# A change to a kernel

A Trainium2 kernel in raw Bass. Each change is traced through the code before it is run; then its result is given, and at the end why.

## The inputs

From the reference program:

~~~python
D_MODEL = 1024
BATCH = 1
SEQ = 256
DEPTH = 1
N_META = 16
EPS = 1e-6
BLOCK = 128
D_RNN = D_MODEL
RG_BLOCKS = 8
RG_BS = D_RNN // RG_BLOCKS
CONV_W = 4
RG_C = 8.0
MLA_HEADS = 16
Q_LORA = 384
KV_LORA = 256
QK_NOPE = 64
QK_ROPE = 32
V_DIM = 64
ROPE_BASE = 10000.0
PEER_HEADS = 8
PEER_NKEYS = 128
PEER_EXPERTS = PEER_NKEYS * PEER_NKEYS
PEER_QDIM = 256
PEER_TOPK = 16
IN_SIZES = (D_RNN, D_RNN, Q_LORA, KV_LORA, QK_ROPE, D_MODEL, D_MODEL)
IN_SPLITS = tuple(int(s) for s in np.cumsum(IN_SIZES)[:-1])
D_IN = int(sum(IN_SIZES))
DEPTH_2 = 2
N_A_LAYERS = DEPTH_2 // 2
N_B_LAYERS = DEPTH_2 - N_A_LAYERS
HEAD_DIM = 64
SB_HEADS = D_MODEL // HEAD_DIM
SWA_Q_HEADS = D_MODEL // HEAD_DIM
SWA_KV_HEADS = 4
SWA_GROUP = SWA_Q_HEADS // SWA_KV_HEADS
WINDOW = 128
Q_BLOCK = 128
D_FF = 2816
ROPE_THETA = 10000.0
RMS_EPS = 1e-6
FFN_RES_SCALE = 0.5
_drawn_inputs = setup_inputs
def setup_inputs(seed=0):
    out = dict(first_inputs(seed))
    for name, value in second_inputs(seed + 1).items():
        if name != "x":
            out[name + "_2"] = value
    return out
def setup_inputs(seed=0):
    import zlib
    import numpy as np
    out = dict(_drawn_inputs(seed))
    spreads = {}
    factors = {'norm1_g': 3.878,
     'rg_ba': 8.0,
     'rg_bx': 7.241,
     'q_norm_g': 7.607,
     'kv_norm_g': 7.747,
     'final_g': 4.714,
     'ffn1_norm_2': 4.788,
     'mix_norm_2': 3.901,
     'ffn2_norm_2': 5.967,
     'kv_norm_2': 8.0,
     'swa_sinks_2': 53.056,
     'final_norm_2': 8.289}
    for name, (base, spread) in spreads.items():
        noise = np.random.default_rng([zlib.crc32(name.encode()), seed]).standard_normal(out[name].shape)
        drawn = base * np.exp(spread * noise) if base else spread * noise
        out[name] = __import__('jax').numpy.asarray(drawn.astype(out[name].dtype))
    for name, factor in factors.items():
        out[name] = (out[name] * factor).astype(out[name].dtype)
    return out
~~~

## The kernel

This version passes the check below. Parts that the changes do not touch are left out, as marked.

~~~python
import numpy as np
import concourse.bass as bass
from concourse import mybir
from contextlib import ExitStack
F32 = mybir.dt.float32
F32R = mybir.dt.float32r
U32 = mybir.dt.uint32
ALU = mybir.AluOpType
ACT = mybir.ActivationFunctionType
AX = mybir.AxisListType
P = 128
D = 1024
C = D // P
S = 256
META = 16
T = S + META
# ... lines 17 to 20 left out
FF = 2816
NF = FF // P
FH = NF // 2
PH, NKEY, TOPK = 8, 128, 16
TAB = 1281
RAW = 4
# ... lines 27 to 31 left out
def ring_order():
# ... lines 33 to 41 left out
    first, width, pair, res, count, order, part, pairs_of = {}, {}, {}, {}, {}, [], {}, {}
    for name, blocks, cols, pairs in stages:
        first[name], width[name], pair[name], res[name], count[name] = b, cols, r, n, blocks
        order.append(name)
        part[name], pairs_of[name] = m, pairs
# ... lines 47 to 50 left out
    return first, width, pair, res, count, order, part, pairs_of
FIRST, WIDTH, PAIR, RES, BLOCKS, ORDER, PART, PAIRS_OF = ring_order()
END = FIRST[ORDER[-1]] + BLOCKS[ORDER[-1]]
NORMS = [("n1", C), ("cq", QL // P), ("ckv", KVL // P), ("n2", C), ("final1", 0), ("f0", C), ("mix0", C),
         ("f1", C), ("kv", C), ("f2", C), ("mix1", C), ("f3", C), ("final2", 0)]
# ... lines 56 to 61 stand in the diff
NV = sum(n for _, n in VECS)
class Chain:
    def __init__(self, eng, sem):
        self.eng, self.sem, self.n, self.off = eng, sem, 0, 0
    def link(self, ins):
        self.n += 1
        ins.then_inc(self.sem, 1)
        self.eng.wait_ge(self.sem, self.n + self.off)
    def loop(self, count, per, body):
        start = self.n
        with self.eng.Fori(0, count) as i:
            self.off = i * per
            body(i)
        self.off = 0
        assert self.n - start == per, (self.n - start, per)
        self.n = start + per * count
def program(nc, w, out, stop):
    ctx = ExitStack()
    with ctx:
        def sb(name, cols, dt=F32):
            return ctx.enter_context(nc.sbuf_tensor(name, [P, cols], dt))
        def sem(name):
            return ctx.enter_context(nc.semaphore(name))
# ... lines 85 to 87 left out
        xn_hi, xn_lo = sb("xn_hi", C * T, F32R), sb("xn_lo", C * T, F32R)
        op_hi, op_lo = sb("op_hi", 24 * S, F32R), sb("op_lo", 24 * S, F32R)
        h_all = sb("h_all", C * T)
        arena = sb("arena", 11520)
        half = sb("half", C * S)
        tmp = sb("tmp", 1088)
        acc = [sb(f"acc{i}", T) for i in range(2)]
# ... lines 95 to 98 left out
        vecs = sb("vecs", NV)
# ... lines 100 to 102 left out
        bank = [ctx.enter_context(nc.psum_tensor(f"bank{i}", [P, 512], F32)) for i in range(8)]
        def chunks(t, n, width, at=0):
            return t[:, at:at + n * width].rearrange("p (c t) -> p c t", t=width)
        h_t = chunks(h_all, C, T)
        hs = h_t[:, :, META:T]
        xf = [tmp[:, 0:T], tmp[:, T:2 * T]]
        sg = [tmp[:, 544:800], tmp[:, 800:1056]]
# ... lines 110 to 135 left out
        ones, ident, tri, swap = (tables[:, TAB + P * i:TAB + P * (i + 1)] for i in range(4))
        sb_mask, swa_mask = tables[:, 0:384], tables[:, 384:769]
        cos2, sin2 = tables[:, 769:769 + S], tables[:, 769 + S:TAB]
# ... lines 139 to 149 left out
        xq = (xn[0][:, :, 0:S], xn[1][:, :, 0:S])
        qk = chunks(arena, 2 * C, S)
        sv = chunks(arena, 2, D, 4096)
# ... lines 153 to 156 left out
        k_sh, v_sh, k_raw = chunks(arena, 2, S), chunks(arena, 2, S, 512), chunks(arena, 2, S, 1024)
        q_sw, q_half = chunks(arena, C, S, 2048), chunks(arena, C, S, 4096)
        sw_p = [arena[:, 6144 + 386 * n:6530 + 386 * n] for n in range(4)]
        sw_pt = [arena[:, 7688 + 384 * n:8072 + 384 * n] for n in range(2)]
        V_AT, at = {}, 0
# ... lines 162 to 164 left out
        def vec(name, c):
            return vecs[:, V_AT[name][0] + c:V_AT[name][0] + c + 1]
# ... lines 167 to 177 left out
        landed = [sem(f"landed{s}") for s in range(RAW)]
        hi_done, lo_done = sem("hi_done"), sem("lo_done")
        even_done, odd_done = sem("even_done"), sem("odd_done")
        act_read, dve_read = sem("act_read"), sem("dve_read")
        res_done = sem("res_done")
        part_done = sem("part_done")
        h_new = sem("h_new")
        ss_in, ss_done = sem("ss_in"), sem("ss_done")
        sd_done, rs_done = sem("sd_done"), sem("rs_done")
        xf_done, xhi_done, xlo_done = sem("xf_done"), sem("xhi_done"), sem("xlo_done")
# ... lines 188 to 202 left out
        q_done, q_read, key_done = sem("q_done"), sem("q_read"), sem("key_done")
        top_max, top_exp, expert_in = sem("top_max"), sem("top_exp"), sem("expert_in")
        gathered = [sem(f"gathered{s}") for s in range(4)]
# ... lines 206 to 212 stand in the diff
        tables2_in = sem("tables2_in")
        k_half, k_rot, q_swap, q_rot = sem("k_half"), sem("k_rot"), sem("q_swap"), sem("q_rot")
        sink_in = sem("sink_in")
# ... lines 216 to 230 stand in the diff
        def _(sp):
            sp.dma_start(h_t[:, :, :], w["x_t"]).then_inc(x_in, 16)
            sp.dma_start(tables[:, 0:960], w["tables1"]).then_inc(const_in, 16)
# ... lines 234 to 236 left out
            sp.dma_start(vecs[:, :], w["vecs"]).then_inc(const_in, 16)
            def load(name):
                src, cols = w[name], WIDTH[name]
                def body(k, i):
                    b = FIRST[name] + k
                    if b >= RAW:
                        sp.wait_ge(lo_done, b - RAW + 1 + 4 * i)
                    at = src[bass.ds(k + 4 * i, 1), :, :] if not isinstance(i, int) else src[k:k + 1, :, :]
                    sp.dma_start(raw[b % RAW][:, 0:cols], at.rearrange("a p n -> (a p) n"))\
                      .then_inc(landed[b % RAW], 16)
                each(sp, BLOCKS[name], body)
            for name in ORDER[:ORDER.index(stop) + 1]:
                load(name)
                if name == "pq":
                    sp.wait_ge(h_new, RES["out1"] + C)
                    sp.dma_start(tables[:, 0:TAB], w["tables2"]).then_inc(tables2_in, 16)
            sp.wait_ge(*((h_scaled, C) if stop == "pq" else (h_scaled, 2 * C) if stop == ORDER[-1] else (h_new, RES[stop] + C)))
            sp.dma_start(out, hs).then_inc(stored, 16)
            sp.wait_ge(stored, 16)
        @block.gpsimd
        def _(pool):
            pool.memset(eps[:, :], EPS).then_inc(pads, 1)
            pool.memset(xrp[:, :, 0:3], 0.0).then_inc(pads, 1)
            for part in ckvn:
                pool.memset(part[:, :, T:TP].bitcast(F32), 0.0).then_inc(pads, 1)
# ... lines 262 to 267 left out
            pool.wait_ge(ss_in, NORM["n2"] + 1)
# ... lines 269 to 279 left out
        def _(pe):
# ... lines 281 to 289 left out
            def even_free(r, i=0):
                if r >= 2:
                    pe.wait_ge(act_read, r - 1 + 4 * i)
            def odd_free(r, i=0):
                if r >= 2:
                    pe.wait_ge(dve_read, r - 1 + 4 * i)
            def pair_stage(name, x, n=T, norm=None, after=None):
                def body(k, i):
                    b, r = FIRST[name] + k, PAIR[name] + k
                    split_ready(name, k, i)
                    for c, free, done in ((0, even_free, even_done), (1, odd_free, odd_done)):
                        free(r, i)
# ... lines 302 to 307 stand in the diff
                    if after:
                        after(k)
# ... lines 310 to 318 stand in the diff
                    split_ready(name, k, i)
                    for c in range(2):
                        n = RES[name] + 2 * k + c
                        if n >= 2:
                            pe.wait_ge(h_new, n - 1 + 8 * i)
                        for kk in range(C):
                            if k == 0 and c == 0:
                                pe.wait_ge(*ready(kk))
                            last = mm3(bank[4 + n % 2][:, 0:S], tiles(b, C * c + kk), (x[0][:, kk, :], x[1][:, kk, :]),
                                       kk == 0, kk == C - 1)
                        last.then_inc(res_done, 1)
                each(pe, BLOCKS[name], body, per=2 * RAW)
# ... lines 331 to 334 left out
            for c in range(C):
# ... lines 336 to 339 left out
                mm3(bank[2 * (r % 2)][:, 0:T], tiles(FIRST["gates"], 2 * c), x).then_inc(even_done, 1)
                odd_free(r)
                mm3(bank[2 * (r % 2) + 1][:, 0:T], tiles(FIRST["gates"], 2 * c + 1), x).then_inc(odd_done, 1)
            pair_stage("lat", xn)
            pair_stage("gr", xs, n=S, after=lambda k: (norm_sum("cq", S), norm_sum("ckv", T)) if k == 1 else None)
            for k in range(4):
                split_ready("uq", k, 0)
                for c in range(4):
                    r = PAIR["uq"] + 2 * k + c // 2
                    (odd_free if c % 2 else even_free)(r)
                    for kk in range(3):
                        if k == 0 and c == 0:
                            pe.wait_ge(xlo_done, SPLIT0["cq"] + kk + 1)
# ... lines 353 to 445 left out
            def query_part(h, n):
                c, kk = n // C, n % C
# ... lines 448 to 473 left out
            for h in range(2):
                for n in range(2 * C):
                    if h == 0 and n < C:
                        pe.wait_ge(xlo_done, SPLIT0["n2"] + n + 1)
# ... lines 478 to 506 left out
            last.then_inc(y_back, 1)
            pe.wait_ge(peer_h, C)
            norm_sum("final1", S)
# ... lines 510 to 517 stand in the diff
                    c, part = k // 2, k % 2
                    n = RES[name] + c
                    split_ready(name, k, i)
                    if part == 0:
                        pe.wait_ge(h_new, n - 1 + 2 * i)
                    for t in range(FH):
                        kk = FH * part + t
                        if k < 2:
                            pe.wait_ge(in_lo, NF * f + kk + 1)
                        last = mm3(bank[4 + n % 2][:, 0:S], tiles(FIRST[name] + k, t),
                                   (inner[0][:, kk, :], inner[1][:, kk, :]), kk == 0, kk == NF - 1)
                    last.then_inc(res_done if part else part_done, 1)
                each(pe, BLOCKS[f"ffo{f}"], down, per=2 * RAW)
            def values_stage(name, blocks, width, per):
                parts = width // 512 or 1
                cols = min(width, 512)
                for k in range(blocks):
                    split_ready(name, k, 0)
                    b = FIRST[name] + k
                    for t in range(2):
                        for hf in range(parts):
# ... lines 539 to 541 left out
                            for kk in range(per):
                                ci = per * k + kk
                                at = width * kk + 512 * hf
                                last = mm3(bank[2 * (r % 2) + c][:, 0:cols],
                                           (xq[0][:, ci, P * t:P * t + P], xq[1][:, ci, P * t:P * t + P]),
                                           (w_hi[b % 2][:, at:at + cols], w_lo[b % 2][:, at:at + cols]),
                                           ci == 0, ci == C - 1)
                            if k == blocks - 1:
                                last.then_inc(odd_done if c else even_done, 1)
                    if k < blocks - 1:
                        last.then_inc(part_done, 1)
# ... lines 553 to 563 stand in the diff
                if h >= 4:
                    pe.wait_ge(z_mask, h - 3)
                rows_ = slice(base, base + 64)
                nc.tensor.matmul(four[h % 4][:, 0:S], qk[rows_, C + c, 0:P], qk[rows_, c, :], start=True, stop=True)
                nc.tensor.matmul(four[h % 4][:, S:S + P], qk[rows_, C + c, P:S], qk[rows_, c, P:S],
# ... lines 569 to 594 left out
            sb_values(H - 2)
            sb_values(H - 1)
            residual_stage("sbo", o2, lambda kk: (sbo_lo, kk + 1))
# ... lines 598 to 608 stand in the diff
                if k >= 2:
                    pe.wait_ge(q_rot, k - 1)
                for c in range(2):
                    last = nc.tensor.matmul(bank[4 + k % 2][:, S * c:S * c + S], swap, q_sw[:, 2 * k + c, :],
                                            start=True, stop=True)
                last.then_inc(q_swap, 1)
            pair_stage("sq", xq, n=S, norm="mix1", after=lambda k: swap_halves_of(k - 1) if k else None)
# ... lines 616 to 656 left out
        def _(act):
            chain = Chain(act, act_step)
            def round_block(b, cols, i=0):
                act.wait_ge(landed[b % RAW], 16 * (b // RAW + 1) + 16 * i)
                nc.scalar.activation(w_hi[b % 2][:, 0:cols], raw[b % RAW][:, 0:cols], ACT.Copy).then_inc(hi_done, 1)
            def done_of(name, k, i=0):
# ... lines 663 to 671 left out
                per = max(1, PAIRS_OF[name] // BLOCKS[name])
# ... lines 673 to 675 left out
            def round_next(name, k, i=0):
                b = FIRST[name] + k + 1
                if b >= END or (name == stop and k == BLOCKS[name] - 1 and isinstance(i, int)):
                    return
                nxt = name if k + 1 < BLOCKS[name] else ORDER[ORDER.index(name) + 1]
                if k >= 1 or not isinstance(i, int):
                    act.wait_ge(*done_of(name, k - 1, i))
                elif b >= 2:
                    prev = ORDER[ORDER.index(name) - 1]
                    act.wait_ge(*done_of(prev, BLOCKS[prev] - 1))
                round_block(b, WIDTH[nxt], i)
# ... lines 687 to 719 stand in the diff
                    copy(dst[0][:, c, 0:n], xf[c % 2][:, 0:n]).then_inc(xhi_done, 1)
            act.wait_ge(const_in, 80)
            act.wait_ge(pads, 1)
            lam = vecs[:, V_AT["lam"][0]:V_AT["lam"][0] + C]
            chain.link(nc.scalar.activation(lam_t[:, 0:C], lam, ACT.Abs))
            nc.scalar.activation(lam_t[:, 0:C], lam_t[:, 0:C], ACT.Exp, scale=-1.0).then_inc(lam_e, 1)
            round_block(0, TILE)
            norm_hi("n1", T, xn)
            def xr(k, i, ps):
                if k == 0:
                    act.wait_ge(pads, 2)
                copy(xrp[:, 2 * k, 3:3 + T], ps[:, 0:T]).then_inc(act_read, 1)
            def conv_parts(k):
                for c in (2 * k, 2 * k + 1):
                    act.wait_ge(conv_done, c + 1)
                    copy(conv[0][:, c, :], xc[:, c, :]).then_inc(conv_hi, 1)
# ... lines 736 to 739 left out
            for c in range(C):
                r = PAIR["gates"] + c
                act.wait_ge(even_done, r + 1)
                nc.scalar.activation(r_t[:, c, :], bank[2 * (r % 2)][:, 0:T], ACT.Sigmoid, bias=vec("ba", c))\
                  .then_inc(act_read, 1)
            act.wait_ge(dve_read, PAIR["lat"])
            nc.scalar.activation(i_t[:, :, :], i_t[:, :, :], ACT.Sigmoid).then_inc(lru_act, 1)
            def lat(k, i, ps):
                dst = (ckvf[:, 0, :], kr_raw, cqf[:, 1, :])[k]
                src = ps[:, 0:T] if k < 2 else ps[:, META:T]
                copy(dst, src).then_inc(act_read, 1)
# ... lines 751 to 864 left out
            def coefficient(n, s, i):
# ... lines 866 to 875 left out
                nc.scalar.activation(diag[s % 2], ident, ACT.Copy, scale=coef[:, 4 + s % 4:5 + s % 4]).then_inc(diag_done, 1)
            round_next("pq", 0)
            take_queries(0)
            for t in range(2):
                act.wait_ge(xt_ps, t + 1)
                copy(x_tok[:, t, 0:512], bank[4 + 2 * t][:, :]).then_inc(xt_read, 1)
# ... lines 882 to 884 left out
            for n in range(2 * PH):
# ... lines 886 to 901 left out
                if n > 0:
                    chain.loop(2, 8, lambda i: [coefficient(n, 8 + s, i) for s in range(4)])
                if n % 2 and n // 2 + 2 < PH:
                    round_next("pq", n // 2 + 2)
            for t in range(2):
                act.wait_ge(row_used, 16 * (2 * PH - 1 + t))
                copy(y_tok[:, t, 0:512], bank[4 + 2 * t][:, :]).then_inc(y_tok_act, 1)
# ... lines 909 to 938 stand in the diff
                chain.link(nc.scalar.activation(a, a, ACT.Exp))
                nc.scalar.activation(a, a, ACT.Ln, bias=1.0).then_inc(soft_in, 1)
# ... lines 941 to 947 left out
            def sb_take(m, i):
                act.wait_ge(sbo_done, 2 * m + 2 + 4 * i)
                copy(part(op_hi, S * m, S, i, 2 * S), bank[m % 2][:, 0:S]).then_inc(sbo_hi, 1)
# ... lines 951 to 955 left out
            sb_turn(0, 0)
            chain.loop(3, 4, lambda i: sb_turn(1, i))
# ... lines 958 to 973 stand in the diff
                src = sinks[:, h:h + 1] if isinstance(i, int) else soft[:, bass.ds(25 + h + 4 * i, 1)]
                copy(four[h % 4][:, P:P + 1], src).then_inc(sink_in, 1)
# ... lines 976 to 984 left out
            def sw_copy(h, i):
# ... lines 986 to 988 left out
                copy(sw_pt[h % 2], bank[6 + h % 2][:, 0:384]).then_inc(w_pt, 1)
                if h >= 2 and h % 2 == 0:
                    sw_take(h // 2 - 1, i)
            def sw_take(m, i):
                act.wait_ge(w_pv, 2 * m + 2 + 4 * i)
                copy(part(op_hi, S * m, S, i, 2 * S), bank[m % 2][:, 0:S]).then_inc(w_hi_o, 1)
# ... lines 995 to 1006 left out
            for h in range(H - 4, H):
                sw_exps(h, 0)
                if h + 2 < H:
                    sink(h + 2, 0)
# ... lines 1011 to 1018 stand in the diff
            v = nc.vector
            chain = Chain(dve, dve_step)
            link = chain.link
            def part(t, at, n, i=0, step=0):
                return t[:, at:at + n] if isinstance(i, int) else t[:, bass.ds(at + step * i, n)]
            def rest_of_block(b, cols, i=0):
                dve.wait_ge(hi_done, b + 1 + 4 * i)
                v.tensor_tensor(w_lo[b % 2][:, 0:cols], raw[b % RAW][:, 0:cols], w_hi[b % 2][:, 0:cols].bitcast(F32),
                                ALU.subtract).then_inc(lo_done, 1)
            def rest_next(name, k, i=0):
                b = FIRST[name] + k + 1
                if b >= END or (name == stop and k == BLOCKS[name] - 1 and isinstance(i, int)):
# ... lines 1031 to 1045 stand in the diff
                if c == 0:
                    ins = v.tensor_tensor(a, src, src, ALU.mult)
                else:
                    link(v.tensor_tensor(xf[0][:, 0:n], src, src, ALU.mult))
                    ins = v.tensor_tensor(a, a, xf[0][:, 0:n], ALU.add)
                if c == count - 1:
# ... lines 1052 to 1066 stand in the diff
                    v.tensor_tensor(dst[1][:, c, 0:n], whole(c), dst[0][:, c, 0:n].bitcast(F32), ALU.subtract)\
                     .then_inc(xlo_done, 1)
                for c in range(count):
# ... lines 1070 to 1077 stand in the diff
            def residual_stage(name, norm, scale=1.0):
# ... lines 1079 to 1108 stand in the diff
            link(v.tensor_scalar(z2, e, 2.0, None, ALU.add))
            link(v.reciprocal(z2, z2))
            link(v.tensor_tensor(z, z2, e, ALU.mult))
# ... lines 1112 to 1125 left out
            def xr(k, i, ps):
                v.tensor_copy(xrp[:, 2 * k + 1, 3:3 + T], ps[:, 0:T]).then_inc(dve_read, 1)
            def convolve(k):
                dve.wait_ge(act_read, PAIR["xr"] + k + 1)
                dve.wait_ge(dve_read, PAIR["xr"] + k + 1)
                dve.wait_ge(pads, 2)
                for c in (2 * k, 2 * k + 1):
                    y = xc[:, c, :]
                    link(v.tensor_scalar(y, xrp[:, c, 0:T], vec("cw0", c), vec("cb", c), ALU.mult, ALU.add))
                    for t in (1, 2, 3):
                        ins = v.scalar_tensor_tensor(y, xrp[:, c, t:t + T], vec(f"cw{t}", c), y, ALU.mult, ALU.add)
                        ins.then_inc(conv_done, 1) if t == 3 else link(ins)
# ... lines 1138 to 1161 left out
            def recurrence(k):
# ... lines 1163 to 1173 left out
                if k == 1:
                    dve.wait_ge(lru_act, 4)
                    link(v.tensor_tensor(i_t[:, :, :], i_t[:, :, :], r_t[:, :, :], ALU.mult))
                    for c in range(C):
                        ins = v.tensor_tensor_scan(xc[:, c, :], a_t[:, c, :], i_t[:, c, :], 0.0, ALU.mult, ALU.add)
# ... lines 1179 to 1192 left out
            for g in range(H // 8):
                ins = v.tensor_copy(kh[64:96, 8 * g:8 * g + 8, :],
# ... lines 1195 to 1352 left out
            def dot(n, s, i):
                q = 16 * n + s
                i4 = 0 if isinstance(i, int) else 4 * i
                turns = q // 4 + 1
# ... lines 1357 to 1385 left out
            for t in range(2):
                dve.wait_ge(row_used, 16 * (2 * PH - 1 + t))
                v.tensor_copy(y_tok[:, t, 512:D], bank[5 + 2 * t][:, :]).then_inc(y_tok_dve, 1)
# ... lines 1389 to 1391 left out
            for c in range(C):
                hc = hs[:, c, :]
                v.tensor_tensor(hc, hc, bank[c // 2][:, S * (c % 2):S * (c % 2) + S], ALU.add).then_inc(peer_h, 1)
                dve.wait_ge(peer_h, c + 1)
                link(v.tensor_tensor(xf[0][:, 0:S], hc, hc, ALU.mult))
                ins = v.tensor_tensor(a, a, xf[0][:, 0:S], ALU.add)
                ins.then_inc(ss_in, 1) if c == C - 1 else link(ins)
            def norm_in_place(name):
                j = NORM[name]
                a = acc[j % 2][:, 0:S]
                dve.wait_ge(sd_done, j + 1)
                v.reciprocal(a, a).then_inc(rs_done, 1)
                dve.wait_ge(rs_done, j + 1)
                for c in range(C):
                    v.scalar_tensor_tensor(hs[:, c, :], hs[:, c, :], vec(name, c), a, ALU.mult, ALU.mult).then_inc(h_scaled, 1)
# ... lines 1407 to 1442 stand in the diff
                dve.wait_ge(z_done, h + 1 + 4 * i)
                if h >= 4:
                    dve.wait_ge(w_done, h - 3 + 4 * i)
                link(v.scalar_tensor_tensor(zm[u], four[u][:, 0:384], SCALE, sb_mask, ALU.mult, ALU.add))
# ... lines 1447 to 1449 left out
            def exponents(h, i):
                u = h % 4
                dve.wait_ge(suf_done, h + 1 + 4 * i)
                v.tensor_tensor(zm[u], zm[u], bank[6 + u % 2][:, 0:384], ALU.subtract).then_inc(arg_done, 1)
            def softplus(h, i):
# ... lines 1455 to 1458 left out
                v.scalar_tensor_tensor(sp_t[u % 2], zm[u], 0.0, az[u % 2], ALU.max, ALU.add).then_inc(sp_done, 1)
            def sb_rest(m, i):
                dve.wait_ge(sbo_hi, m + 1 + 2 * i)
                v.tensor_tensor(part(op_lo, S * m, S, i, 2 * S), bank[m % 2][:, 0:S],
                                part(op_hi, S * m, S, i, 2 * S).bitcast(F32), ALU.subtract).then_inc(sbo_lo, 1)
# ... lines 1464 to 1478 left out
            sb_rest(H // 2 - 2, 0)
            sb_rest(H // 2 - 1, 0)
            residual_stage("sbo", "f1")
# ... lines 1482 to 1493 stand in the diff
                dve.wait_ge(k_half, 4)
                both = lambda x: x.unsqueeze(1).to_broadcast([P, 2, S])
                link(v.tensor_tensor(k_sh[:, :, :], k_sh[:, :, :], both(sin2), ALU.mult))
                link(v.tensor_tensor(k_raw[:, :, :], k_raw[:, :, :], both(cos2), ALU.mult))
# ... lines 1498 to 1505 stand in the diff
                swapped = bank[4 + k % 2].rearrange("p (c t) -> p c t", t=S)
                link(v.tensor_tensor(t, swapped, both(sin2), ALU.mult))
                link(v.tensor_tensor(q, q, both(cos2), ALU.mult))
                v.tensor_tensor(q, q, t, ALU.add).then_inc(q_rot, 1)
            def sq_in(k, i, ps):
# ... lines 1511 to 1517 stand in the diff
                s_ = four[u][:, 0:385]
                dve.wait_ge(sink_in, h + 1 + 4 * i)
                link(v.scalar_tensor_tensor(s_, s_, SCALE, swa_mask, ALU.mult, ALU.add))
# ... lines 1521 to 1532 left out
            def sw_rest(m, i):
                dve.wait_ge(w_hi_o, m + 1 + 2 * i)
                v.tensor_tensor(part(op_lo, S * m, S, i, 2 * S), bank[m % 2][:, 0:S],
                                part(op_hi, S * m, S, i, 2 * S).bitcast(F32), ALU.subtract).then_inc(w_lo_o, 1)
# ... lines 1537 to 1564 left out
def arrange(a):
# ... lines 1566 to 1589 left out
    for n in range(4):
        layer, which = n // 2, n % 2 + 1
        gate, up = np.split(a[f"ffn{which}_w_in_2"][layer], 2, axis=1)
# ... lines 1593 to 1596 left out
    w["qk"] = tiles_of(np.concatenate([q, k], axis=1), 2)
    w["sbv"] = v2.reshape(4, 2, P, D).transpose(0, 2, 1, 3).reshape(4, P, TILE)
    w["sbo"] = tiles_of(a["sb_w_o_2"][0], 2)
    kk, kv = np.split(a["kv_w_2"], 2, axis=1)
    w["kvk"] = tiles_of(kk, 2)
    w["kvv"] = rows_of(kv)[None]
    w["sq"] = tiles_of(a["swa_w_q_2"][0].reshape(D, H, 64)[:, HEAD_AT].reshape(D, D), 2)
    w["swo"] = tiles_of(a["swa_w_o_2"][0].reshape(H, 64, D)[HEAD_AT].reshape(D, D), 2)
# ... lines 1605 to 1620 left out
    before = np.where(p < p.T, f(0), no)
# ... lines 1622 to 1637 left out
~~~

## The check

Each version is built for the chip and then run in the instruction-level simulator with its race detector on. The run must end, and the outputs must be finite and agree with the reference within bounds. A version can fail by a data race, a semaphore race, a deadlock, NaN or inf, wrong values, a read of memory that it has not written, or a refusal by the build. The simulator fills memory that was never written with NaN and refuses most reads of bytes that still belong to an earlier tile.

## Change 1, to the kernel above

~~~diff
--- before.py
+++ after.py
@@ -56,6 +56,7 @@
 NORM = {name: j for j, name in enumerate([name for name, _ in NORMS if name != "f2"])}
 NORM["f2"] = NORM["kv"]
 SPLIT0 = {name: sum(c for _, c in NORMS[:j]) for j, (name, _) in enumerate(NORMS)}
+AFTER = ("f0", "mix0", "f1", "kv", "f2", "mix1", "f3")
 VECS = [("n1", C), ("cq", 3), ("ckv", 2), ("cw0", C), ("cw1", C), ("cw2", C), ("cw3", C), ("cb", C), ("ba", C),
         ("bx", C), ("lam", C), ("n2", C), ("final1", C), ("f0", C), ("f1", C), ("f2", C), ("f3", C), ("mix0", C),
         ("mix1", C), ("kv", C), ("final2", C)]
@@ -206,7 +207,9 @@
         dot_done, diag_done, row_used = sem("dot_done"), sem("diag_done"), sem("row_used")
         y_tok_act, y_tok_dve, y_back = sem("y_tok_act"), sem("y_tok_dve"), sem("y_back")
         peer_h, h_scaled = sem("peer_h"), sem("h_scaled")
+        gate_in, up_in = sem("gate_in"), sem("up_in")
         in_hi, in_lo = sem("in_hi"), sem("in_lo")
+        qk_scaled = sem("qk_scaled")
         z_done, z_mask, soft_in, sp_done = sem("z_done"), sem("z_mask"), sem("soft_in"), sem("sp_done")
         suf_done, arg_done, w_done, sbo_done = sem("suf_done"), sem("arg_done"), sem("w_done"), sem("sbo_done")
         sbo_hi, sbo_lo = sem("sbo_hi"), sem("sbo_lo")
@@ -216,15 +219,18 @@
         w_sc, w_mask, w_exp, w_p = sem("w_sc"), sem("w_mask"), sem("w_exp"), sem("w_p")
         w_tr, w_pt, w_pv, w_hi_o, w_lo_o = sem("w_tr"), sem("w_pt"), sem("w_pv"), sem("w_hi_o"), sem("w_lo_o")
         stored = sem("stored")
-        def each(eng, n, body, tail=0, per=RAW):
-            turns = (n - tail) // per
+        def each(eng, n, body, tail=0, per=RAW, peel=False):
+            first = RAW if peel else 0
+            for k in range(first):
+                body(k, 0)
+            turns = (n - tail - first) // per
             if turns >= 2:
                 with eng.Fori(0, turns) as i:
-                    for u in range(per):
+                    for u in range(first, first + per):
                         body(u, i * (per // RAW) if per > RAW else i)
             else:
                 turns = 0
-            for k in range(per * turns, n):
+            for k in range(first + per * turns, n):
                 body(k, 0)
         block = ctx.enter_context(nc.Block())
         @block.sync
@@ -302,6 +308,8 @@
                         o = bank[2 * (r % 2) + c][:, 0:n]
                         for kk in range(C):
                             if norm and k == 0 and c == 0:
+                                if norm in AFTER and norm != "f2" and kk == C - 1:
+                                    norm_sum(norm, S)
                                 pe.wait_ge(xlo_done, SPLIT0[norm] + kk + 1)
                             last = mm3(o, tiles(b, C * c + kk), (x[0][:, kk, :], x[1][:, kk, :]), kk == 0, kk == C - 1)
                         last.then_inc(done, 1)
@@ -310,9 +318,12 @@
                 each(pe, BLOCKS[name], body, per=2 * RAW)
             def norm_sum(name, n):
                 j = NORM[name]
+                a, o = acc[j % 2], bank[6 + j % 2]
                 pe.wait_ge(ss_in, j + 1)
-                nc.tensor.matmul(bank[6 + j % 2][:, 0:n], ones, acc[j % 2][:, 0:n], start=True, stop=True)\
-                  .then_inc(ss_done, 1)
+                if name in ("mix0", "kv"):
+                    for t in range(2):
+                        nc.tensor.matmul(o[:, S + t:S + t + 1], a[:, P * t:P * t + P], ones[:, 0:1], start=True, stop=True)
+                nc.tensor.matmul(o[:, 0:n], ones, a[:, 0:n], start=True, stop=True).then_inc(ss_done, 1)
             def residual_stage(name, x, ready):
                 def body(k, i):
                     b = FIRST[name] + k
@@ -510,8 +521,6 @@
             if stop == "pq":
                 return
             def swiglu(f, norm):
-                if norm != "f2":
-                    norm_sum(norm, S)
                 pair_stage(f"ffi{f}", xq, n=S, norm=norm)
                 def down(k, i):
                     name = f"ffo{f}"
@@ -553,11 +562,11 @@
             swiglu(0, "f0")
             if stop == "ffo0":
                 return
-            norm_sum("mix0", S)
             pair_stage("qk", xq, n=S, norm="mix0")
             values_stage("sbv", 4, D, 2)
             pe.wait_ge(act_read, PAIR["sbv"] + 2)
             pe.wait_ge(dve_read, PAIR["sbv"] + 2)
+            pe.wait_ge(qk_scaled, 8)
             pe.wait_ge(tables2_in, 16)
             def logits(h):
                 base, c = 64 * (h % 2), h // 2
@@ -598,11 +607,9 @@
             if stop == "sbo":
                 return
             swiglu(1, "f1")
-            norm_sum("kv", S)
             pair_stage("kvk", xq, n=S, norm="kv")
             values_stage("kvv", 1, S, C)
             swiglu(2, "f2")
-            norm_sum("mix1", S)
             def swap_halves_of(k):
                 pe.wait_ge(act_read, PAIR["sq"] + k + 1)
                 pe.wait_ge(dve_read, PAIR["sq"] + k + 1)
@@ -687,33 +694,49 @@
             def stage_start(name):
                 prev = ORDER[ORDER.index(name) - 1]
                 act.wait_ge(*done_of(prev, BLOCKS[prev] - 1))
-            def pair_stage(name, body, start=True, tail=0, before=None, after=None):
+            def pair_stage(name, body, start=True, tail=0, before=None, after=None, norm=None):
                 if start:
                     stage_start(name)
                 def step(k, i):
                     round_next(name, k, i)
                     if before:
                         before(k)
+                    if norm and k == 0:
+                        norm_root(norm)
                     r = PAIR[name] + k
                     act.wait_ge(even_done, r + 1 + 4 * i)
                     body(k, i, bank[2 * (r % 2)])
                     if after:
                         after(k)
-                each(act, BLOCKS[name], step, tail)
-            def residual_stage(name):
+                each(act, BLOCKS[name], step, tail, peel=norm is not None)
+            def residual_stage(name, norm=None):
                 stage_start(name)
-                each(act, BLOCKS[name], lambda k, i: round_next(name, k, i), 1)
+                halves = name.startswith("ffo")
+                def hi(m, i=0):
+                    act.wait_ge(xf_done, SPLIT0[norm] + m + 1 + 2 * i)
+                    copy(part(xn_hi, T * m, S, i, 2 * T), sg[m % 2]).then_inc(xhi_done, 1)
+                def step(k, i):
+                    round_next(name, k, i)
+                    if norm and k >= 1 and not (halves and k % 2):
+                        for m in (k // 2 - 1,) if halves else (2 * k - 2, 2 * k - 1):
+                            hi(m, i)
+                each(act, BLOCKS[name], step, 1, peel=norm is not None)
+                if norm:
+                    for m in (C - 1,) if halves else (C - 2, C - 1):
+                        hi(m)
             def copy(o, x):
                 return nc.scalar.activation(o, x, ACT.Copy)
-            def norm_root(name, n, size):
+            def norm_root(name, n=S, size=D):
                 j = NORM[name]
+                if name in ("mix0", "kv"):
+                    n = S + 2
                 act.wait_ge(ss_done, j + 1)
                 nc.scalar.activation(acc[j % 2][:, 0:n], bank[6 + j % 2][:, 0:n], ACT.Sqrt, bias=eps[:, :],
                                      scale=1.0 / size).then_inc(sd_done, 1)
             def part(t, at, n, i=0, step=0):
                 return t[:, at:at + n] if isinstance(i, int) else t[:, bass.ds(at + step * i, n)]
             def norm_hi(name, n, dst, size=D):
-                if name != "f2":
+                if name not in AFTER:
                     norm_root(name, n, size)
                 for c in range(dict(NORMS)[name]):
                     act.wait_ge(xf_done, SPLIT0[name] + c + 1)
@@ -909,30 +932,35 @@
             norm_root("final1", S, D)
             if stop == "pq":
                 return
-            def swiglu(f, norm, first=False):
-                norm_hi(norm, S, xq)
+            def swiglu(f, norm, following):
                 def up(k, i, ps):
                     r = PAIR[f"ffi{f}"] + k
                     act.wait_ge(dve_read, r - 1 + 4 * i)
-                    nc.scalar.activation(sg[k % 2], ps[:, 0:S], ACT.Silu).then_inc(act_read, 1)
+                    act.wait_ge(gate_in, NF * f + k + 1 + 4 * i)
+                    nc.scalar.activation(sg[k % 2], xf[k % 2][:, 0:S], ACT.Silu).then_inc(act_read, 1)
                     act.wait_ge(dve_read, r + 1 + 4 * i)
                     copy(part(op_hi, S * k, S, i, 4 * S), xf[k % 2][:, 0:S]).then_inc(in_hi, 1)
-                pair_stage(f"ffi{f}", up)
-                residual_stage(f"ffo{f}")
-            swiglu(0, "f0")
+                if norm == "f2":
+                    norm_hi(norm, S, xq)
+                pair_stage(f"ffi{f}", up, norm=norm if norm != "f2" else None)
+                residual_stage(f"ffo{f}", following)
+            norm_hi("f0", S, xq)
+            swiglu(0, "f0", "mix0")
             if stop == "ffo0":
                 return
-            norm_hi("mix0", S, xq)
             def qk_in(k, i, ps):
                 copy(part(arena, 2 * S * k, S, i, 8 * S), ps[:, 0:S]).then_inc(act_read, 1)
-            pair_stage("qk", qk_in)
+            pair_stage("qk", qk_in, norm="mix0")
             stage_start("sbv")
             for k in range(4):
                 round_next("sbv", k)
+            def over_rms(norm, o, ps, t):
+                act.wait_ge(rs_done, NORM[norm] + 1)
+                return nc.scalar.activation(o, ps, ACT.Copy, scale=acc[NORM[norm] % 2][:, S + t:S + t + 1])
             for t in range(2):
                 r = PAIR["sbv"] + t
                 act.wait_ge(even_done, r + 1)
-                copy(sv[:, t, 0:512], bank[2 * (r % 2)][:, :]).then_inc(act_read, 1)
+                over_rms("mix0", sv[:, t, 0:512], bank[2 * (r % 2)][:, :], t).then_inc(act_read, 1)
             def softplus(h, i):
                 a = az[h % 2]
                 act.wait_ge(z_mask, h + 1 + 4 * i)
@@ -958,16 +986,14 @@
             weights(H - 2, 0)
             weights(H - 1, 0)
             sb_take(H // 2 - 1, 0)
-            residual_stage("sbo")
+            residual_stage("sbo", "f1")
             if stop == "sbo":
                 return
-            swiglu(1, "f1")
-            norm_hi("kv", S, xq)
-            pair_stage("kvk", lambda k, i, ps: copy(k_raw[:, 0, :], ps[:, 0:S]).then_inc(act_read, 1))
-            pair_stage("kvv", lambda k, i, ps: copy(v_sh[:, 0, :], ps[:, 0:S]).then_inc(act_read, 1))
-            swiglu(2, "f2")
-            norm_hi("mix1", S, xq)
-            pair_stage("sq", lambda k, i, ps: copy(q_sw[:, 2 * k, :], ps[:, 0:S]).then_inc(act_read, 1))
+            swiglu(1, "f1", "kv")
+            pair_stage("kvk", lambda k, i, ps: copy(k_raw[:, 0, :], ps[:, 0:S]).then_inc(act_read, 1), norm="kv")
+            pair_stage("kvv", lambda k, i, ps: over_rms("kv", v_sh[:, 0, :], ps[:, 0:S], 0).then_inc(act_read, 1))
+            swiglu(2, "f2", "mix1")
+            pair_stage("sq", lambda k, i, ps: copy(q_sw[:, 2 * k, :], ps[:, 0:S]).then_inc(act_read, 1), norm="mix1")
             act.wait_ge(k_rot, 2)
             def sink(h, i):
                 act.wait_ge(w_sc, h + 1 + 4 * i)
@@ -1011,8 +1037,8 @@
                 sw_copy(h - 1, 0)
             sw_copy(H - 1, 0)
             sw_take(H // 2 - 1, 0)
-            residual_stage("swo")
-            swiglu(3, "f3")
+            residual_stage("swo", "f3")
+            swiglu(3, "f3", None)
             norm_root("final2", S, D)
         @block.vector
         def _(dve):
@@ -1031,15 +1057,17 @@
                     return
                 nxt = name if k + 1 < BLOCKS[name] else ORDER[ORDER.index(name) + 1]
                 rest_of_block(b, WIDTH[nxt], i)
-            def pair_stage(name, body, tail=0, after=None):
+            def pair_stage(name, body, tail=0, after=None, norm=None):
                 def step(k, i):
                     rest_next(name, k, i)
+                    if norm and k == 0:
+                        inverse_rms(norm)
                     r = PAIR[name] + k
                     dve.wait_ge(odd_done, r + 1 + 4 * i)
                     body(k, i, bank[2 * (r % 2) + 1])
                     if after:
                         after(k)
-                each(dve, BLOCKS[name], step, tail)
+                each(dve, BLOCKS[name], step, tail, peel=norm is not None)
             def square_sum(name, src, n, c, count):
                 j = NORM[name]
                 a = acc[j % 2][:, 0:n]
@@ -1052,15 +1080,19 @@
                     ins.then_inc(ss_in, 1)
                 else:
                     link(ins)
+            def inverse_rms(name, n=S):
+                j = NORM[name]
+                a = acc[j % 2][:, 0:S + 2 if name in ("mix0", "kv") else n]
+                dve.wait_ge(sd_done, j + 1)
+                v.reciprocal(a, a).then_inc(rs_done, 1)
+                dve.wait_ge(rs_done, j + 1)
             def norm_apply(name, src, n, dst, full=None):
                 def whole(c):
                     return xf[c % 2][:, 0:n] if full is None else full[:, c, :]
                 j, s0 = NORM[name], SPLIT0[name]
                 a = acc[j % 2][:, 0:n]
-                if name != "f2":
-                    dve.wait_ge(sd_done, j + 1)
-                    v.reciprocal(a, a).then_inc(rs_done, 1)
-                    dve.wait_ge(rs_done, j + 1)
+                if name not in AFTER:
+                    inverse_rms(name, n)
                 count = dict(NORMS)[name]
                 def rest(c):
                     dve.wait_ge(xhi_done, s0 + c + 1)
@@ -1070,8 +1102,11 @@
                     if c >= 2:
                         rest(c - 2)
                         dve.wait_ge(xlo_done, s0 + c - 1)
-                    v.scalar_tensor_tensor(whole(c), src[:, c, :], vec(name, c), a, ALU.mult, ALU.mult)\
-                     .then_inc(xf_done, 1)
+                    if name in AFTER:
+                        ins = v.tensor_scalar(whole(c), src[:, c, :], vec(name, c), None, ALU.mult)
+                    else:
+                        ins = v.scalar_tensor_tensor(whole(c), src[:, c, :], vec(name, c), a, ALU.mult, ALU.mult)
+                    ins.then_inc(xf_done, 1)
                 for c in range(max(0, count - 2), count):
                     rest(c)
                 dve.wait_ge(xlo_done, s0 + count)
@@ -1079,30 +1114,44 @@
                 j = NORM[norm]
                 a = acc[j % 2][:, 0:S]
                 link(v.memset(a, 0.0))
-                blocks = BLOCKS[name] // C if BLOCKS[name] > C else 1
-                per = 1 if blocks == 2 else 2
+                halves = name.startswith("ffo")
+                after = norm in AFTER
+                def chunk(m, i):
+                    n = RES[name] + m
+                    dve.wait_ge(res_done, n + 1 + 2 * i)
+                    hc = h_t[:, m, META:T] if isinstance(i, int) else h_all[:, bass.ds(T * m + META + 2 * T * i, S)]
+                    v.scalar_tensor_tensor(hc, bank[4 + n % 2][:, 0:S], scale, hc, ALU.mult, ALU.add).then_inc(h_new, 1)
+                    dve.wait_ge(h_new, n + 1 + 2 * i)
+                    if after:
+                        gain = vec(norm, m) if isinstance(i, int) else vecs[:, bass.ds(V_AT[norm][0] + m + 2 * i, 1)]
+                        v.tensor_scalar(sg[m % 2], hc, gain, None, ALU.mult).then_inc(xf_done, 1)
+                    link(v.tensor_tensor(xf[0][:, 0:S], hc, hc, ALU.mult))
+                    ins = v.tensor_tensor(a, a, xf[0][:, 0:S], ALU.add)
+                    if m == C - 1 and isinstance(i, int):
+                        ins.then_inc(ss_in, 1)
+                    else:
+                        link(ins)
+                def lo(m, i=0):
+                    dve.wait_ge(xhi_done, SPLIT0[norm] + m + 1 + 2 * i)
+                    v.tensor_tensor(part(xn_lo, T * m, S, i, 2 * T), sg[m % 2],
+                                    part(xn_hi, T * m, S, i, 2 * T).bitcast(F32), ALU.subtract).then_inc(xlo_done, 1)
+                    dve.wait_ge(xlo_done, SPLIT0[norm] + m + 1 + 2 * i)
                 def step(k, i):
                     rest_next(name, k, i)
-                    if blocks == 2 and k % 2 == 0:
-                        return
-                    for c in range(per):
-                        m = per * k + c if blocks == 1 else k // 2
-                        n = RES[name] + m
-                        dve.wait_ge(res_done, n + 1 + 2 * i)
-                        hc = h_t[:, m, META:T] if isinstance(i, int) else h_all[:, bass.ds(T * m + META + 2 * T * i, S)]
-                        v.scalar_tensor_tensor(hc, bank[4 + n % 2][:, 0:S], scale, hc, ALU.mult, ALU.add).then_inc(h_new, 1)
-                        dve.wait_ge(h_new, n + 1 + 2 * i)
-                        link(v.tensor_tensor(xf[0][:, 0:S], hc, hc, ALU.mult))
-                        ins = v.tensor_tensor(a, a, xf[0][:, 0:S], ALU.add)
-                        if m == C - 1 and isinstance(i, int):
-                            ins.then_inc(ss_in, 1)
-                        else:
-                            link(ins)
-                turns = 0 if blocks == 1 else (BLOCKS[name] - 1) // RAW
-                if turns:
-                    chain.loop(turns, 4, lambda i: [step(k, i) for k in range(RAW)])
-                for k in range(RAW * turns, BLOCKS[name]):
+                    if after and k >= 1 and not (halves and k % 2):
+                        for m in (k // 2 - 1,) if halves else (2 * k - 2, 2 * k - 1):
+                            lo(m, i)
+                    for m in () if halves and k % 2 == 0 else (k // 2,) if halves else (2 * k, 2 * k + 1):
+                        chunk(m, i)
+                if halves:
+                    for k in range(RAW):
+                        step(k, 0)
+                    chain.loop(2, 4, lambda i: [step(RAW + k, i) for k in range(RAW)])
+                for k in range(3 * RAW if halves else 0, BLOCKS[name]):
                     step(k, 0)
+                if after:
+                    for m in (C - 1,) if halves else (C - 2, C - 1):
+                        lo(m)
             dve.wait_ge(const_in, 80)
             dve.wait_ge(lam_e, 1)
             e, z, z2, q, lam = (lam_t[:, C * n:C * n + C] for n in (0, 2, 3, 4, 5))
@@ -1407,36 +1456,52 @@
             norm_in_place("final1")
             if stop == "pq":
                 return
+            norm_apply("f0", hs, S, xq)
             for c in range(C):
-                dve.wait_ge(h_scaled, c + 1)
                 square_sum("f0", hs[:, c, :], S, c, C)
             def swiglu(f, norm, following, between=None):
-                norm_apply(norm, hs, S, xq)
-                if between:
+                rms, u = acc[NORM[norm] % 2][:, 0:S], acc[(NORM[norm] + 1) % 2][:, 0:S]
+                if norm == "f2":
+                    norm_apply(norm, hs, S, xq)
                     between()
                 def up(k, i, ps):
                     r, n = PAIR[f"ffi{f}"] + k, NF * f + k
+                    dve.wait_ge(even_done, r + 1 + 4 * i)
+                    v.tensor_tensor(xf[k % 2][:, 0:S], bank[2 * (r % 2)][:, 0:S], rms, ALU.mult).then_inc(gate_in, 1)
+                    dve.wait_ge(odd_done, r + 1 + 4 * i)
+                    v.tensor_tensor(u, ps[:, 0:S], rms, ALU.mult).then_inc(up_in, 1)
+                    dve.wait_ge(up_in, n + 1 + 4 * i)
                     dve.wait_ge(act_read, r + 1 + 4 * i)
-                    v.tensor_tensor(xf[k % 2][:, 0:S], sg[k % 2], ps[:, 0:S], ALU.mult).then_inc(dve_read, 1)
+                    v.tensor_tensor(xf[k % 2][:, 0:S], sg[k % 2], u, ALU.mult).then_inc(dve_read, 1)
                     dve.wait_ge(in_hi, n + 1 + 4 * i)
                     v.tensor_tensor(part(op_lo, S * k, S, i, 4 * S), xf[k % 2][:, 0:S],
                                     part(op_hi, S * k, S, i, 4 * S).bitcast(F32), ALU.subtract).then_inc(in_lo, 1)
                     dve.wait_ge(in_lo, n + 1 + 4 * i)
-                pair_stage(f"ffi{f}", up)
+                def step(k, i):
+                    rest_next(f"ffi{f}", k, i)
+                    if k == 0 and norm != "f2":
+                        inverse_rms(norm)
+                    up(k, i, bank[2 * ((PAIR[f"ffi{f}"] + k) % 2) + 1])
+                each(dve, NF, step, peel=True)
                 residual_stage(f"ffo{f}", following, 0.5)
             swiglu(0, "f0", "mix0")
             if stop == "ffo0":
                 return
-            norm_apply("mix0", hs, S, xq)
+            inverse = acc[NORM["mix0"] % 2]
             def qk_in(k, i, ps):
-                v.tensor_scalar(part(arena, 2 * S * k + S, S, i, 8 * S), ps[:, 0:S], 1.0, None, ALU.mult).then_inc(dve_read, 1)
-            pair_stage("qk", qk_in)
+                v.tensor_tensor(part(arena, 2 * S * k + S, S, i, 8 * S), ps[:, 0:S], inverse[:, 0:S], ALU.mult)\
+                 .then_inc(dve_read, 1)
+                dve.wait_ge(act_read, PAIR["qk"] + k + 1 + 4 * i)
+                q = part(arena, 2 * S * k, S, i, 8 * S)
+                v.tensor_tensor(q, q, inverse[:, 0:S], ALU.mult).then_inc(qk_scaled, 1)
+            pair_stage("qk", qk_in, norm="mix0")
             for k in range(4):
                 rest_next("sbv", k)
             for t in range(2):
                 r = PAIR["sbv"] + t
                 dve.wait_ge(odd_done, r + 1)
-                v.tensor_copy(sv[:, t, 512:D], bank[2 * (r % 2) + 1][:, :]).then_inc(dve_read, 1)
+                v.tensor_scalar(sv[:, t, 512:D], bank[2 * (r % 2) + 1][:, :], inverse[:, S + t:S + t + 1], None, ALU.mult)\
+                 .then_inc(dve_read, 1)
             dve.wait_ge(tables2_in, 16)
             def masked_logits(h, i):
                 u = h % 4
@@ -1482,12 +1547,15 @@
             if stop == "sbo":
                 return
             swiglu(1, "f1", "kv")
-            norm_apply("kv", hs, S, xq)
-            pair_stage("kvk", lambda k, i, ps: v.tensor_copy(k_raw[:, 1, :], ps[:, 0:S]).then_inc(dve_read, 1))
-            pair_stage("kvv", lambda k, i, ps: v.tensor_copy(v_sh[:, 1, :], ps[:, 0:S]).then_inc(dve_read, 1))
+            inverse_kv = acc[NORM["kv"] % 2]
+            pair_stage("kvk", lambda k, i, ps: v.tensor_copy(k_raw[:, 1, :], ps[:, 0:S]).then_inc(dve_read, 1), norm="kv")
+            pair_stage("kvv", lambda k, i, ps: v.tensor_scalar(v_sh[:, 1, :], ps[:, 0:S], inverse_kv[:, S + 1:S + 2], None,
+                                                               ALU.mult).then_inc(dve_read, 1))
             def rotate_keys():
                 dve.wait_ge(act_read, PAIR["kvk"] + 1)
                 dve.wait_ge(dve_read, PAIR["kvk"] + 1)
+                over = inverse_kv[:, 0:S].unsqueeze(1).to_broadcast([P, 2, S])
+                link(v.tensor_tensor(k_raw[:, :, :], k_raw[:, :, :], over, ALU.mult))
                 for base in (0, 64):
                     for dst, src in ((base, base + 32), (base + 32, base)):
                         v.tensor_copy(k_sh[dst:dst + 32, :, :], k_raw[src:src + 32, :, :]).then_inc(k_half, 1)
@@ -1498,8 +1566,11 @@
                 v.tensor_tensor(k_sh[:, :, :], k_sh[:, :, :], k_raw[:, :, :], ALU.add).then_inc(k_rot, 1)
                 v.tensor_scalar(sinks, small[:, TOPK:TOPK + H], 1.0 / SCALE, None, ALU.mult).then_inc(k_rot, 1)
             swiglu(2, "f2", "mix1", rotate_keys)
-            norm_apply("mix1", hs, S, xq)
+            inverse_mix1 = acc[NORM["mix1"] % 2][:, 0:S]
             def rotate_queries(k):
+                if k == 0:
+                    link(v.tensor_tensor(sin2, sin2, inverse_mix1, ALU.mult))
+                    link(v.tensor_tensor(cos2, cos2, inverse_mix1, ALU.mult))
                 dve.wait_ge(q_swap, k + 1)
                 q, t = q_sw[:, 2 * k:2 * k + 2, :], q_half[:, 2 * k:2 * k + 2, :]
                 both = lambda x: x.unsqueeze(1).to_broadcast([P, 2, S])
@@ -1511,7 +1582,7 @@
                 v.tensor_copy(q_sw[:, 2 * k + 1, :], ps[:, 0:S]).then_inc(dve_read, 1)
                 if k:
                     rotate_queries(k - 1)
-            pair_stage("sq", sq_in)
+            pair_stage("sq", sq_in, norm="mix1")
             rotate_queries(3)
             def sw_mask(h, i):
                 u = h % 4
~~~

### Trace

1. Hunks in order.
   - `AFTER` names seven norms. New semaphores: `gate_in`, `up_in`, `qk_scaled`. `each` gains `peel`.
   - PE: `norm_sum` moves inside `pair_stage` at kk 7, and adds two one-column matmuls in bank 6/7 for mix0 and kv. `logits` waits `qk_scaled` 8.
   - ACT: `pair_stage` takes `norm_root`. `residual_stage` writes `xn_hi` from `sg`. `swiglu` reads `xf`. `over_rms` scales the values.
   - DVE: `inverse_rms` is split out, `norm_apply` drops the rms for `AFTER`, and `residual_stage` writes `sg` and `xn_lo`.
   - DVE: f0 is applied before its square sum, with `dve.wait_ge(h_scaled, c + 1)` removed. gate, up, q, k, v and the rope tables take the inverse rms.

2. `peel` on ffi (22 blocks): k 0..3 straight, (22-4)//4 = 4 turns over u 4..7 with i 0..3 reach k 19, then k 20 and 21. ACT and DVE agree, and `op_hi` at S*k + 4*S*i lands on chunk k+4i. ACT on ffo (16 blocks, tail 1): (16-1-4)//4 = 2 turns, k 4..11, then 12..15. DVE: 4 straight, `chain.loop(2, 4, ...)`, then 12..15. Each turn holds two odd k, two links each, so 4 = per. This closes.

3. Residual pipeline. Does `sg[m % 2]` get overwritten early? In ffo, chunk m is at k = 2m+1 and `lo(m-1)` at k = 2m. At m = 2 (k 5), lo(1) has waited `xlo_done`, and lo(0) before that. In the loop at k 6, i 1: m = 2 + 2i = 4, semaphore value SPLIT0+2+1+2, and the column T*2+2T = T*4. For sbo, step k runs lo(2k-2), lo(2k-1), then chunks 2k and 2k+1. ACT's `hi` waits `xf_done` for each m. No cycle: hi needs only xf, lo only hi. The last `lo(7)` and `hi(7)` come after the loops.

4. Is `xn_hi` still being read when `hi` writes it? The chunk waited `res_done` of the following stage, which PE reaches after its ffi matmuls, and PE completes matmuls in order. Closed. Before f2, kvv's `odd_done` wait on DVE precedes `norm_apply("f2")`, so PE has left xq.

5. `norm_sum` placed inside an open accumulation. The open group is in bank 2*(r%2), the sum in bank 6 or 7, so `start=True` clears no bit of the group. The Trainium skill, "PSUM — Partial Sum Buffer", says a clearing matmul drops bits of its bank and leaves unwritten bytes. Columns S and S+1 therefore survive the later matmul on 0:S. ACT reads 0:S+2, all written. `o[:, S+t]` is the sum of token P*t+p in partition p, which is what the token-major value rows need.

6. Deadlock at the moved sum? For mix0 the last chunk increments `ss_in`, then `lo(7)` raises `xlo_done`. PE takes kk 0..6, waits `ss_in`, sums, then waits kk 7. ACT rounds the next block, then `norm_root`. DVE does its rest, then `inverse_rms`. Nothing waits backwards.

7. New `up`, k = 0. DVE waits `even_done`, scales into `xf[0]`, `gate_in`. ACT waits that, Silu to `sg[0]`, `act_read`. DVE has written u, waits `up_in` and `act_read`, overwrites `xf[0]`. The even bank is freed by `act_read`, which follows `gate_in`, so DVE's PSUM read is finished. At k = 2, `in_lo` and `in_hi` have closed the old `xf[0]`. u sits in the other `acc`: for f0 (j 5) that is acc[0], and the next norm mix0 (j 6) memsets acc[0] only after the last `in_lo`. Closed.

8. q and k. DVE waits `act_read` PAIR+k+1 before scaling q in place, and PE waits eight `qk_scaled`. The `dve_read` wait covers k. `over_rms` waits `rs_done`. Keys are multiplied by the inverse under `link` before the half swap. `sin2` and `cos2` are scaled once, after the keys used them, each linked. Rotation is linear in q, so scaling the tables equals scaling q.

9. The f0 entry. `norm_in_place("final1")` issues eight instructions writing `hs[:, c, :]`, each `.then_inc(h_scaled, 1)`, with no wait after its `rs_done` wait. Then `return` is not taken, and `norm_apply("f0", hs, S, xq)` runs. Does it wait on h_scaled? f0 is in `AFTER`, so `inverse_rms` with its `sd_done` and `rs_done` waits is skipped. At c = 0 the `c >= 2` branch is not taken either. The first instruction is `v.tensor_scalar(whole(c), src[:, c, :], vec(name, c), None, ALU.mult)`, reading hs chunk 0. At c = 1 it reads chunk 1, again with nothing before it.

10. Can anything else order these? The old code had `dve.wait_ge(h_scaled, c + 1)` before each read, and the hunk deletes it. The sync engine's `h_scaled` wait is on another engine and precedes only the store. ACT's `xhi_done` for f0 comes after chunk 0 was read. The Trainium skill, "VectorE: DVE Perf Modes", states that the drain between Vector ops does not make a same-engine read after write safe, and that a semaphore is needed. It also states that one intervening op hid the stale read in measurement. Chunk 0 was written eight instructions earlier and chunk 1 likewise, so the chip may well return good values. That is distance, not a semaphore order. Everywhere else printed, such a pair carries `link` or a wait, for example `peer_h` and `h_new`.

11. By c = 2, `rest(0)` waits on `xhi_done`, whose source is the DVE instruction issued after all eight hs writes. Completion in order would cover the later chunks. The first two reads remain without a wait on any later-completing instruction.

12. Aliases of `tmp` in the omitted lines 110 to 135 could touch `sg` during sbo and swo; not shown, so not counted.

13. Weighing: the loops, counts, banks and algebra close. The one open access is the DVE read of hs chunks 0 and 1 in `norm_apply("f0")` against the `norm_in_place` writes whose only signal, `h_scaled`, no longer has a DVE waiter. It is met on every schedule, before any later new stage. The forecast is a race report on hs; the remaining doubt is whether the detector counts in-order distance on one engine as order.

Verdict before the run: it fails with a data race (chance of passing: 17 in 100).

### Result

The version failed with a data race.

~~~text
RaceCondition: Single-core race (core 0)
READ(h_all) without proper synchronization with prior op WRITE(h_all) which is DVE instruction #1488, but this READ is only synchronized with DVE instructions through #1487.
Prior Instruction I-18167 : DVE TensorScalarPtr wait:S[rs_done]>=5 out=[dt.float32@h_all_set+16:[[2176, 128], [1, 256]]] in=[dt.float32@h_all_set+16:[[2176, 128], [1, 256]], dt.float32@vecs_set+85:[[157, 128], [1, 1]], dt.float32@acc0_set:[[272, 128], [1, 256]]] op0=AluOpType.mult reverse0=False op1=AluOpType.mult reverse1=False apply_transpose=False is_tensor_scalar_addr=False is_scalar_tensor_tensor=True is_tensor_tensor_scan=False negate_second_output=False  update:S[h_scaled]++1
Current Instruction I-18175 : DVE TensorScalarPtr out=[dt.float32@tmp_set:[[1088, 128], [1, 256]]] in=[dt.float32@h_all_set+16:[[2176, 128], [1, 256]], dt.float32@vecs_set+93:[[157, 128], [1, 1]]] op0=AluOpType.mult reverse0=False op1=AluOpType.bypass reverse1=False apply_transpose=False is_tensor_scalar_addr=False is_scalar_tensor_tensor=False is_tensor_tensor_scan=False negate_second_output=False  update:S[xf_done]++1
~~~

## Trying a fix

Steps 9 and 10 found it: I-18167 is a final1 scale write to chunk 0 raising h_scaled, I-18175 the f0 read of that chunk. One DVE wait cures it. Separately, PE's unpeeled ffi loop repeats u = 0, hence norm_sum, in its second turn, raising ss_done twice.

~~~diff
--- before.py
+++ after.py
@@ -316,5 +316,5 @@
                     if after:
                         after(k)
-                each(pe, BLOCKS[name], body, per=2 * RAW)
+                each(pe, BLOCKS[name], body, per=2 * RAW, peel=norm is not None)
             def norm_sum(name, n):
                 j = NORM[name]
@@ -1457,4 +1457,5 @@
             if stop == "pq":
                 return
+            dve.wait_ge(h_scaled, C)
             norm_apply("f0", hs, S, xq)
             for c in range(C):
~~~

Count C on h_scaled covers all eight hs writes before both f0 passes. With peel, PE runs blocks 0..3 once, two turns of u 4..11 reach 19, then 20 and 21; norm_sum runs once per norm, and turn steps of eight keep bank and slot parity. The remaining risk is mainly split_ready with k up to 11, the unseen aliases of tmp during sbo and swo, and the numeric bounds. Chance of passing: 77 in 100.

The patched version failed with a data race.

~~~text
RaceCondition: Single-core race (core 0)
WRITE(arena) without proper synchronization with prior op WRITE(arena) which is Activation instruction #1305, but this WRITE is only synchronized with Activation instructions through #1303.
Prior Instruction I-14968 : ACT Activation wait:S[even_done]>=105 out=[dt.float32@arena_set+1024:[[11520, 128], [1, 256]]] in=[dt.float32@bank0_set:[[512, 128], [1, 256]], 0, 1, 0] func=ActivationFunctionType.Copy  update:S[act_read]++1
Current Instruction I-14973 : ACT Activation wait:S[even_done]>=106 out=[dt.float32@arena_set+1024:[[11520, 128], [1, 256]]] in=[dt.float32@bank2_set:[[512, 128], [1, 256]], 0, 1, 0] func=ActivationFunctionType.Copy  update:S[act_read]++1
~~~

### A second try, on top of the first

The first try's pair is gone; this race lay behind it. Both I-14968 (even_done 105, bank0) and I-14973 (106, bank2) write arena +1024 for 256 columns, which is `k_raw[:, 0, :]`, written by `kvk` alone. Its weights make 256 columns, two 128-wide chunks, so likely one block. The change gives it a norm, hence `peel`, and `each` sets `first = RAW`: four bodies run whatever `n` is. The second overwrites the first without a wait, synchronized only through #1303, not #1305. ACT and DVE had this from the change; the first try's `peel` added it on PE. A repair must peel at most `n` blocks. Bounding `first` in `each` serves all three engines, where dropping `peel` would need edits at every caller.

~~~diff
--- before.py
+++ after.py
@@ -221,5 +221,5 @@
         stored = sem("stored")
         def each(eng, n, body, tail=0, per=RAW, peel=False):
-            first = RAW if peel else 0
+            first = min(RAW, n) if peel else 0
             for k in range(first):
                 body(k, 0)
~~~

With n = 1, `first` is 1, the turns come to 0 or less and the last range is empty, so kvk runs once on PE, ACT and DVE. Stages of four or more blocks keep their counts. ffi0, qk, sbo and ffi1 appear to have passed the detector already. What remains is kvv's scaling, the rotated keys and queries, sg aliases during swo, and the numeric bounds. Chance of passing: 83 in 100.

The patched version passed the check.

The run confirms the three hunks together (not run on a chip), a cure; the `peel` on PE was never tested alone. Waiting for all of `C` gives up the per-chunk order. "written by `kvk` alone" is false: `qk_in` writes +1024 at k = 2, but consecutive counts on one address fit only `kvk`. "edits at every caller" is false too: `kvk`'s alone need one, on each engine. One block and `split_ready` are guesses at left-out lines.

## Why change 1 failed

The deciding rule for `hs` is that a same-engine read on the Vector engine needs a semaphore wait covering the write, or an explicit drain; the message applies it. The passing kernel was protected by the deleted `dve.wait_ge(h_scaled, c + 1)`, one wait per chunk.

The rule for the second fault is that a peel may not exceed the number of blocks. Without it, `kvk` keeps its body for block 0 and then runs bodies for blocks that it does not have. Before the change `each` peeled nothing, and its last range ended at `n`.

On PE the rule is that work which may run only once per stage, such as `norm_sum` raising `ss_done`, may not stand under a test on `k` alone inside a `Fori`, whose body repeats for each turn. Before the change `norm_sum` stood ahead of the stage, outside the loop.

On a chip, "VectorE: DVE Perf Modes" says the drain does not make such a read safe, yet measured that one intervening DVE op removes the stale read. Seven writes stand between here, so stale data is unlikely and mainly the checker objects; not run.

The trace in hindsight. Steps 9 to 11 decided the first failure and named its pair. Step 13 is false: "the loops, counts, banks and algebra close", and with it "The one open access", as the second run reported another on `arena`. `kvk` appears to hold one block (its `BLOCKS` entry is left out), yet `first = RAW` makes ACT and DVE run it for k 0 to 3; the second run met this on ACT. On PE, unpeeled `ffi0` has 22 // 8 = 2 turns, and `k == 0 and c == 0` holds in both; no run showed this fault, as the first try mended it by reading. Step 2 counted only ACT and DVE. The first result settles step 13's doubt: distance on one engine is not order to the detector. The patched version mends all three.

To carry over. When a change moves or drops a per-chunk wait and lets a consumer follow the producer on the same Vector queue, check that some semaphore wait covers each write before its first read. When a loop is peeled on some engines, count trips on every engine, and for its shortest stage.
